# A change to a kernel

A Trainium2 kernel in Tile. Each change is traced through the code before it is run; then its result is given, and at the end why.

## The inputs

From the reference program:

~~~python
D_MODEL = 2048
BATCH = 1
SEQ = 256
DEPTH = 2
W_CONV = D_MODEL // 2
HEAD_DIM = 64
N_Q_HEADS = (D_MODEL // 2) // HEAD_DIM
N_KV_HEADS = N_Q_HEADS // 4
GQA_GROUP = N_Q_HEADS // N_KV_HEADS
W_ATT = N_Q_HEADS * HEAD_DIM
W_KV = N_KV_HEADS * HEAD_DIM
W_MIX = W_CONV + W_ATT
IN_SPLITS = [W_CONV, W_CONV, W_CONV, W_ATT, W_KV, W_KV, W_ATT]
W_IN = sum(IN_SPLITS)
CONV_WIDTH = 31
CONV_PAD = CONV_WIDTH // 2
WINDOW = 128
BLK = 128
NUM_BUCKETS = 32
MAX_DISTANCE = 128
PLE_DIM = 256
EPS = 1e-6
NEG = -1e30
kernel_name = "hybrid_conv_swa_parallel_encoder"
_drawn_inputs = setup_inputs
def setup_inputs(seed: int = 0) -> dict:
    key = jax.random.key(seed)
    ks = jax.random.split(key, 16)
    f32 = jnp.float32
    nrm = lambda k, shp, s: (jax.random.normal(k, shp, f32) * s)
    return {
        "x": nrm(ks[0], (BATCH, SEQ, D_MODEL), 1.0),
        "p": nrm(ks[1], (DEPTH, BATCH, SEQ, PLE_DIM), 1.0),
        "norm_g": 1.0 + nrm(ks[2], (DEPTH, D_MODEL), 0.02),
        "w_in": nrm(ks[3], (DEPTH, D_MODEL, W_IN), D_MODEL ** -0.5),
        "conv_w": nrm(ks[4], (DEPTH, CONV_WIDTH, W_CONV), CONV_WIDTH ** -0.5),
        "conv_b": nrm(ks[5], (DEPTH, W_CONV), 0.02),
        "cln_g": 1.0 + nrm(ks[6], (DEPTH, W_CONV), 0.02),
        "cln_b": nrm(ks[7], (DEPTH, W_CONV), 0.02),
        "sink": nrm(ks[8], (DEPTH, N_Q_HEADS), 0.5),
        "rel_bias": nrm(ks[9], (NUM_BUCKETS, N_Q_HEADS), 0.5),
        "w_out": nrm(ks[10], (DEPTH, W_MIX, D_MODEL), W_MIX ** -0.5),
        "w_pe": nrm(ks[11], (DEPTH, PLE_DIM, D_MODEL), PLE_DIM ** -0.5),
        "pe_g": 1.0 + nrm(ks[12], (DEPTH, D_MODEL), 0.02),
        "w_pg": nrm(ks[13], (DEPTH, D_MODEL, D_MODEL), D_MODEL ** -0.5),
        "final_g": 1.0 + nrm(ks[14], (D_MODEL,), 0.02),
    }
def setup_inputs(seed=0):
    import zlib
    import numpy as np
    out = dict(_drawn_inputs(seed))
    spreads = {}
    factors = {'norm_g': 6.237,
     'conv_b': 4.911,
     'cln_g': 8.0,
     'cln_b': 8.0,
     'sink': 8.0,
     'pe_g': 23.48,
     'final_g': 7.728}
    for name, (base, spread) in spreads.items():
        noise = np.random.default_rng([zlib.crc32(name.encode()), seed]).standard_normal(out[name].shape)
        drawn = base * np.exp(spread * noise) if base else spread * noise
        out[name] = __import__('jax').numpy.asarray(drawn.astype(out[name].dtype))
    for name, factor in factors.items():
        out[name] = (out[name] * factor).astype(out[name].dtype)
    return out
~~~

## The kernel

This version passes the check below. Lines that stand in the diff are not repeated here, as marked.

~~~python
from contextlib import ExitStack
import numpy as np
import concourse.bass as bass
import concourse.tile as tile
from concourse import mybir
from concourse.masks import make_identity
from concourse._compat import with_exitstack
F32 = mybir.dt.float32
F32R = mybir.dt.float32r
AF = mybir.ActivationFunctionType
ALU = mybir.AluOpType
PSUM = bass.MemoryType.PSUM
DRAM = bass.MemoryType.DRAM
P = 128
D = 2048
S = 256
DEPTH = 2
KT = D // P
W_CONV = 1024
NCT = W_CONV // P
HD = 64
NQ = 16
NKV = 4
W_ATT = NQ * HD
W_KV = NKV * HD
TAPS = 31
PAD = TAPS // 2
PLE = 256
EPS = 1e-6
NEG = -1e30
NUM_BUCKETS = 32
MAX_DISTANCE = 128
WINDOW = 128
NREL = 2 * S - 1
HALF = 1024
OFF_VAL, OFF_GLU, OFF_Z = 0, W_CONV, 2 * W_CONV
OFF_Q = 3 * W_CONV
OFF_K = OFF_Q + W_ATT
OFF_V = OFF_K + W_KV
# ... lines 40 to 45 stand in the diff
def backwards(a):
    (ps, pn), (st, n) = a.ap
    return bass.AP(a.tensor, a.offset + st * (n - 1), [[ps, pn], [-st, n]])
def tile_cols(j):
    return np.arange(j * P, (j + 1) * P)
def weight_halves():
    out = []
# ... lines 53 to 73 stand in the diff
        out.append(("w_out", tile_cols(j), 0, 8))
    for j in range(NB_FIRST, KT):
        out.append(("w_out", tile_cols(j), 8, 8))
        out.append(("w_out", tile_cols(j), 0, 8))
    for j in range(KT):
        std("w_pg", tile_cols(j))
    return out
HALVES = weight_halves()
NHALF = len(HALVES)
NCHUNK = NHALF // 2
PW = 16 + TAPS * NCT + 3 * NCT + 16
PO_G, PO_CW, PO_CB, PO_LG, PO_LB, PO_PE = 0, 16, 16 + TAPS * NCT, 16 + (TAPS + 1) * NCT, 16 + (TAPS + 2) * NCT, 16 + (TAPS + 3) * NCT
# ... lines 86 to 94 stand in the diff
    dram = ctx.enter_context(tc.tile_pool(name="dram", bufs=1, space=DRAM))
    def bigt(name, dt=F32):
# ... lines 97 to 104 stand in the diff
        r = wraw.tile([P, 2, HALF], F32, tag="raw", name=f"raw{c}")
        nc.sync.dma_start(r.rearrange("p a b -> p (a b)"), wst[c])
        raws[c] = r
    def split(h):
        raw = raws[h // 2][:, h % 2, :]
        hi = wspl.tile([P, HALF], F32R, tag="hi", name=f"hi{h}")
        lo = wspl.tile([P, HALF], F32R, tag="lo", name=f"lo{h}")
# ... lines 112 to 148 stand in the diff
    make_identity(nc, ident)
    ones = cst.tile([P, P], F32, name="ones")
    nc.vector.memset(ones, 1.0)
    mhalf = cst.tile([P, 2], F32, name="mhalf")
    nc.vector.memset(mhalf, -0.5)
# ... lines 154 to 174 stand in the diff
        t = wk.tile([P, 2, 3 * P], F32, name=f"bias{i}", tag="bias", bufs=2)
        base = fscr[2 * i:2 * i + 2, :]
# ... lines 177 to 211 stand in the diff
        return a.unsqueeze(1).broadcast_to([P, 2, S])
    def mm3(o, wh, wl, xh, xl, start, stop):
        nc.tensor.matmul(o, wh, xh, start=start, stop=False, skip_group_check=True)
        nc.tensor.matmul(o, wh, xl, start=False, stop=False, skip_group_check=True)
        nc.tensor.matmul(o, wl, xh, start=False, stop=stop, skip_group_check=True)
# ... lines 217 to 232 stand in the diff
            step(b[:, x, :], X, x == 0, False)
            step(b[:, x, :], X, False, True)
        return b
# ... lines 236 to 274 stand in the diff
                if s == 0:
                    continue
                lo_, hi_ = max(0, -s), min(S, S - s)
# ... lines 278 to 300 stand in the diff
            Cursor.h += 1
            hi, lo = (x.rearrange("p (k c) -> p k c", k=4) for x in get(n))
            for kk in range(4):
                k = 4 * q + kk
                for b in range(2):
                    xh, xl = (hg[x][k // 8][:, k % 8, b * P:(b + 1) * P] for x in range(2))
                    o = vb[b][:, 0, :]
                    nc.tensor.matmul(o, xh, hi[:, kk, :], start=(k == 0), stop=False)
                    nc.tensor.matmul(o, xl, hi[:, kk, :], start=False, stop=False)
                    nc.tensor.matmul(o, xh, lo[:, kk, :], start=False, stop=(k == KT - 1))
# ... lines 311 to 368 stand in the diff
                for hh in range(2):
# ... lines 370 to 392 stand in the diff
            for t in range(NCT):
                nc.tensor.matmul(mb[:, 0, :], ones, acc[:, t, :], start=(t == 0), stop=(t == NCT - 1))
            mu = wk.tile([P, S], F32, name="mu", tag="mu", bufs=1)
# ... lines 396 to 479 stand in the diff
                resid(j - 1, ob[j // 2])
        for j in range(NB_FIRST, KT, 2):
            b = bank(f"o{l}_{j}")
            for x in range(2):
# ... lines 484 to 521 stand in the diff
    ret = (rel > 0).astype(np.int32) * half
    n = np.abs(rel)
    max_exact = half // 2
    large = max_exact + (np.log(np.maximum(n, 1) / max_exact) / np.log(MAX_DISTANCE / max_exact)
                         * (half - max_exact)).astype(np.int32)
    large = np.minimum(large, half - 1)
    return ret + np.where(n < max_exact, n, large), n <= WINDOW
def band_onehot():
    b, band = buckets()
    m = np.zeros((NUM_BUCKETS + 1, NREL), np.float32)
    m[np.where(band, b, NUM_BUCKETS), np.arange(NREL)] = -1.0
    return np.ascontiguousarray(m[:, ::-1])
def rows(v):
    return np.asarray(v).reshape(-1, P).T
def pack(inputs):
    x, p = (np.asarray(inputs[k]) for k in ("x", "p"))
    W = {k: np.asarray(inputs[k]) for k in ("w_in", "w_out", "w_pg", "w_pe")}
    perm = np.concatenate([np.arange(W_CONV)] + [W_CONV + head_cols(i) for i in range(8)])
    W["w_out"] = W["w_out"][:, perm, :]
    wst = np.empty((DEPTH * NCHUNK, P, 2, HALF), np.float32)
    for l in range(DEPTH):
        for n, (name, cols, k0, nk) in enumerate(HALVES):
            w = W[name][l]
            if name == "w_pe":
                w = w[:, cols * 512:(cols + 1) * 512].reshape(2, P, 4, P).transpose(1, 2, 0, 3)
            else:
                w = w[k0 * P:(k0 + nk) * P][:, cols].reshape(nk, P, len(cols)).transpose(1, 0, 2)
            c = l * NHALF + n
            wst[c // 2, :, c % 2, :] = w.reshape(P, HALF)
    heads = np.array(PAIRS).reshape(-1)
    par = []
    for l in range(DEPTH):
        cw = np.asarray(inputs["conv_w"])[l].reshape(TAPS, NCT, P).transpose(2, 1, 0).reshape(P, -1)
        par += [rows(inputs["norm_g"][l]), cw, rows(inputs["conv_b"][l]), rows(inputs["cln_g"][l]),
                rows(inputs["cln_b"][l]), rows(inputs["pe_g"][l])]
    par.append(rows(inputs["final_g"]))
    return {
        "xT": np.ascontiguousarray(x[0].T.reshape(KT, P, S).transpose(1, 0, 2)),
        "pT": np.ascontiguousarray(p[:, 0].transpose(0, 2, 1).reshape(DEPTH, 2, P, S).transpose(0, 2, 1, 3)),
        "wst": wst.reshape(DEPTH * NCHUNK, P, 2 * HALF),
        "par": np.ascontiguousarray(np.concatenate(par, axis=1)),
        "relb": np.ascontiguousarray(np.asarray(inputs["rel_bias"])[:, heads]),
        "sinkp": np.ascontiguousarray(np.asarray(inputs["sink"])[:, heads].reshape(-1)),
        "onehot": band_onehot(),
    }
def kernel(**inputs):
    import concourse.bacc as _bacc
    from concourse.bass_utils import run_bass_kernel_spmd as _run
    nc = _bacc.Bacc("TRN2", target_bir_lowering=False, num_devices=1)
    arrays, args = {}, []
    for name, a in pack(inputs).items():
        arrays[f"in_{name}"] = a
        args.append(nc.dram_tensor(f"in_{name}", a.shape, mybir.dt.from_np(a.dtype), kind="ExternalInput").ap())
    args.append(nc.dram_tensor("out_t", (P, KT, S), F32, kind="ExternalOutput").ap())
    with tile.TileContext(nc) as tc:
        trunk_kernel(tc, *args)
    r = _run(nc, [arrays], core_ids=[0])
    o = np.asarray(r.results[0]["out_t"])
    return np.ascontiguousarray(o.transpose(2, 1, 0).reshape(1, S, D))
~~~

## The check

Each version is built for the chip and then run in the instruction-level simulator with its race detector on. The run must end, and the outputs must be finite and agree with the reference within bounds. A version can fail by a data race, a semaphore race, a deadlock, NaN or inf, wrong values, a read of memory that it has not written, or a refusal by the build. The simulator fills memory that was never written with NaN and refuses most reads of bytes that still belong to an earlier tile. Tile gives a tile its slot at its first write; tiles of one tag take their slots in the order in which the code first writes them, while other ready work may be reordered; a deadlock over slots is found when the kernel is built.

## Change 1, to the kernel above

~~~diff
--- before.py
+++ after.py
@@ -40,6 +40,11 @@
 OFF_BZ = OFF_V + W_KV
 PAIRS = [(8 * t + i, 8 * t + 4 + i) for t in range(2) for i in range(4)]
 NB_FIRST = 14
+NSPL = 5
+MAN = 'DVE,PE,Activation'
+NWARM = 4
+QQ = ((5, 6), (2, 3))
+FIRST_TILES = [(0, 1)] + [(t,) for t in range(2, NCT)]
 def head_cols(i):
     a, b = PAIRS[i]
     return np.concatenate([np.arange(a * HD, (a + 1) * HD), np.arange(b * HD, (b + 1) * HD)])
@@ -53,21 +58,23 @@
     def std(name, cols):
         out.append((name, cols, 0, 8))
         out.append((name, cols, 8, 8))
-    for t in range(NCT):
-        std("w_in", OFF_VAL + tile_cols(t))
-        std("w_in", OFF_GLU + tile_cols(t))
+    for q in range(4):
+        out.append(("w_pe", q, 0, 2))
+    for ts in FIRST_TILES:
+        for k0 in (0, 8):
+            for t in ts:
+                for off in (OFF_VAL, OFF_GLU):
+                    out.append(("w_in", off + tile_cols(t), k0, 8))
     for t in range(2):
         std("w_in", OFF_K + tile_cols(t))
     for q in range(4):
         out.append(("w_in", OFF_V + np.arange(W_KV), 4 * q, 4))
-    for i in range(8):
-        std("w_in", OFF_BZ + head_cols(i))
-    for i in range(8):
-        std("w_in", OFF_Q + head_cols(i))
+    for i in range(0, 8, 2):
+        for off in (OFF_BZ, OFF_Q):
+            for x in range(2):
+                std("w_in", off + head_cols(i + x))
     for t in range(NCT):
         std("w_in", OFF_Z + tile_cols(t))
-    for q in range(4):
-        out.append(("w_pe", q, 0, 2))
     for j in range(NB_FIRST):
         out.append(("w_out", tile_cols(j), 8, 8))
     for j in range(NB_FIRST):
@@ -86,9 +93,12 @@
 @with_exitstack
 def trunk_kernel(ctx: ExitStack, tc: tile.TileContext, xT, pT, wst, par, relb, sinkp, onehot, out):
     nc = tc.nc
-    big = ctx.enter_context(tc.tile_pool(name="big", bufs=12))
+    ET = mybir.EngineType
+    if MAN:
+        ctx.enter_context(tc.manual_schedule(engines={getattr(ET, x) for x in MAN.split(",")}))
+    big = ctx.enter_context(tc.tile_pool(name="big", bufs=10))
     wraw = ctx.enter_context(tc.tile_pool(name="wraw", bufs=3))
-    wspl = ctx.enter_context(tc.tile_pool(name="wspl", bufs=4))
+    wspl = ctx.enter_context(tc.tile_pool(name="wspl", bufs=NSPL))
     cst = ctx.enter_context(tc.tile_pool(name="cst", bufs=1))
     wk = ctx.enter_context(tc.tile_pool(name="wk", bufs=2))
     ps = ctx.enter_context(tc.tile_pool(name="ps", bufs=8, space=PSUM))
@@ -97,8 +107,8 @@
         return big.tile([P, 8, S], dt, tag="big", name=name)
     def bank(name):
         return ps.tile([P, 2, S], F32, tag="ps", name=name)
-    LD, LS = 3, 3
-    state = {"raw": -1, "spl": -1}
+    LD, LS = 3, NSPL - 1
+    state = {"raw": -1, "spl": 3, "credit": 0.0}
     raws, spl = {}, {}
     TOT = NHALF * DEPTH
     def load(c):
@@ -112,37 +122,82 @@
         nc.scalar.copy(hi, raw)
         nc.vector.tensor_sub(lo, raw, hi.bitcast(F32))
         spl[h] = (hi, lo)
-    def get(h):
-        while state["spl"] < min(h + LS, TOT - 1):
+    def ahead(h):
+        while state["spl"] < min(h, TOT - 1):
             n = state["spl"] + 1
             while state["raw"] < min(n // 2 + LD - 1, TOT // 2 - 1):
                 state["raw"] += 1
                 load(state["raw"])
-            split(n)
+            if HALVES[n % NHALF][0] != "w_pe":
+                split(n)
             state["spl"] = n
+    def get(h):
+        r = h % NHALF
+        if r < 12:
+            ahead(h + (r | 1) + 2 - r)
+        else:
+            ahead(h - r + NHALF + 5 if r + LS >= NHALF else h + LS)
         return spl.pop(h)
     conv_q, side = [], []
-    def pump(taps=4):
-        while taps > 0 and conv_q:
+    RATES = (3.3, 2.6, 3.3)
+    def pump(taps=None):
+        taps = RATES[(Cursor.h % NHALF > 4 + 32 + 8 + 12) + (Cursor.h % NHALF > 4 + 32 + 8 + 32 + 4)] if taps is None else taps
+        state["credit"] += taps
+        while state["credit"] >= 1 and conv_q:
+            g = conv_q.pop(0)
             try:
-                next(conv_q[0])
-                taps -= 1
+                next(g)
+                state["credit"] -= 1
+                conv_q.insert(1, g)
             except StopIteration:
-                conv_q.pop(0)
+                pass
+        if not conv_q:
+            state["credit"] = 0.0
         for g in list(side):
             try:
                 next(g)
             except StopIteration:
                 side.remove(g)
+    def later(f, *args):
+        def g():
+            f(*args)
+            return
+            yield
+        side.append(g())
+    def wait(n):
+        for _ in range(n):
+            yield
     def drain():
         while conv_q or side:
             pump(64)
+    zeros = wk.tile([P, S], F32, name="zeros", tag="sq", bufs=3)
+    nc.vector.memset(zeros, 0.0)
+    wb = bank("warm")
+    for _ in range(NWARM):
+        nc.tensor.matmul(wb[:, 0, :], zeros[:, 0:P], zeros, start=True, stop=True)
+    def load_p(l):
+        pf = wk.tile([P, 2, S], F32, name=f"p{l}", tag="v", bufs=1)
+        (nc.sync if l == 0 else nc.gpsimd).dma_start(pf, pT[l])
+        return pf
+    def load_half(c, x):
+        if x == 0:
+            raws[c] = wraw.tile([P, 2, HALF], F32, tag="raw", name=f"raw{c}")
+        nc.sync.dma_start(raws[c][:, x, :], wst[c, :, x * HALF:(x + 1) * HALF])
+    def load_x(k):
+        nc.sync.dma_start(h[k // 8][:, k % 8:k % 8 + 4, :], xT[:, k:k + 4, :])
     h = [bigt(f"x{i}") for i in range(2)]
-    for i in range(2):
-        for q in range(2):
-            nc.scalar.dma_start(h[i][:, 4 * q:4 * q + 4, :], xT[:, 8 * i + 4 * q:8 * i + 4 * q + 4, :])
+    pf = load_p(0)
+    load_half(0, 0)
+    load_x(0)
+    load_half(0, 1)
+    load_x(4)
+    load_half(1, 0)
+    load_x(8)
+    load_x(12)
+    load_half(1, 1)
+    state["raw"] = 1
     pars = cst.tile([P, DEPTH * PW + 16], F32, name="pars")
-    nc.scalar.dma_start(pars, par)
+    nc.sync.dma_start(pars, par)
     def pcol(l, o):
         return pars[:, l * PW + o:l * PW + o + 1]
     ident = cst.tile([P, P], F32, name="ident")
@@ -154,21 +209,22 @@
     relt = cst.tile([NUM_BUCKETS + 1, NQ], F32, name="relt")
     nc.vector.memset(relt[NUM_BUCKETS:NUM_BUCKETS + 1, :], NEG)
     nc.gpsimd.dma_start(relt[0:NUM_BUCKETS, :], relb)
-    oh = wk.tile([NUM_BUCKETS + 1, NREL], F32, name="oh", tag="sq")
+    oh = wk.tile([NUM_BUCKETS + 1, NREL], F32, name="oh", tag="sq", bufs=3)
     nc.gpsimd.dma_start(oh, onehot)
     sinkt = cst.tile([P, DEPTH * NQ], F32, name="sinkt")
     nc.gpsimd.dma_start(sinkt, sinkp.partition_broadcast(P))
     nsink = cst.tile([P, DEPTH * NQ], F32, name="nsink")
-    nc.vector.tensor_scalar(nsink, sinkt, -1.0, None, ALU.mult)
     kpad = [[cst.tile([P, 2, S], F32R, name=f"kpad{t}{x}") for x in "hl"] for t in range(2)]
     for t in range(2):
         for k in kpad[t]:
             nc.gpsimd.memset(k.bitcast(F32), 0.0)
     fscr = dram.tile([NQ, 512], F32, name="fscr")
+    hscr = dram.tile([P, KT, S], F32, name="hscr")
     def bias_prep():
+        nc.vector.tensor_scalar(nsink, sinkt, -1.0, None, ALU.mult)
         b = bank("fps").rearrange("p a b -> p (a b)")
         nc.tensor.matmul(b[0:NQ, 0:NREL], relt, oh, start=True, stop=True)
-        fs = wk.tile([NQ, NREL], F32, name="fs", tag="sq")
+        fs = wk.tile([NQ, NREL], F32, name="fs", tag="sq", bufs=3)
         nc.vector.tensor_copy(fs, b[0:NQ, 0:NREL])
         nc.gpsimd.dma_start(fscr[:, 0:NREL], fs)
     def load_bias(i):
@@ -177,35 +233,39 @@
         src = bass.AP(base.tensor, base.offset, [[1, P], [512, 2], [1, 3 * P]])
         nc.gpsimd.dma_start(t, src)
         return t
-    def rstd(acc_halves, dim, name, bcast=True):
-        res = {}
-        def run():
-            c = bank(name + "c")
-            n = len(acc_halves)
-            for b in range(2):
-                for x, a in enumerate(acc_halves):
-                    nc.tensor.matmul(c[:, 0, b:b + 1], a[:, b * P:(b + 1) * P], ones[:, 0:1],
-                                     start=(x == 0 and b == 0), stop=(x == n - 1), skip_group_check=True)
-            v = wk.tile([P, 2], F32, name=name + "v", tag="rv")
-            nc.vector.tensor_scalar(v, c[:, 0, 0:2], 1.0 / dim, EPS, ALU.mult, ALU.add)
-            col = wk.tile([P, 2], F32, name=name + "col", tag="rcol")
-            nc.gpsimd.tensor_tensor(col, v, mhalf, ALU.pow)
-            res["col"] = col
-            dg = wk.tile([P, 2, P], F32, name=name + "dg", tag="rdg", bufs=1)
-            for b in range(2):
-                nc.vector.tensor_scalar(dg[:, b, :], ident, col[:, b:b + 1], None, ALU.mult)
-            yield
-            bb = bank(name + "b")
-            nc.tensor.matmul(bb[:, 0, :], ones, dg.rearrange("p a b -> p (a b)"), start=True, stop=True)
-            rb = wk.tile([P, S], F32, name=name + "rb", tag="rb")
-            nc.scalar.copy(rb, bb[:, 0, :])
-            res["b"] = rb
-        return run(), res
+    def rstd_col(parts, dim, name):
+        c = bank(name + "c")
+        for b in range(2):
+            for x, a in enumerate(parts):
+                nc.tensor.matmul(c[:, 0, b:b + 1], a[:, b * P:(b + 1) * P], ones[:, 0:1],
+                                 start=(x == 0 and b == 0), stop=(x == len(parts) - 1), skip_group_check=True)
+        v = wk.tile([P, 2], F32, name=name + "v", tag="rv")
+        nc.vector.tensor_scalar(v, c[:, 0, 0:2], 1.0 / dim, EPS, ALU.mult, ALU.add)
+        col = wk.tile([P, 2], F32, name=name + "col", tag="rcol")
+        nc.gpsimd.tensor_tensor(col, v, mhalf, ALU.pow)
+        dg = wk.tile([P, 2, P], F32, name=name + "dg", tag="rdg", bufs=1)
+        for b in range(2):
+            nc.vector.tensor_scalar(dg[:, b, :], ident, col[:, b:b + 1], None, ALU.mult)
+        return dg
+    def rstd_row(dg, name, tag="rb", copy=True):
+        bb = bank(name + "b")
+        nc.tensor.matmul(bb[:, 0, :], ones, dg.rearrange("p a b -> p (a b)"), start=True, stop=True)
+        if not copy:
+            return bb[:, 0, :]
+        rb = wk.tile([P, S], F32, name=name + "rb", tag=tag, bufs=1)
+        nc.scalar.copy(rb, bb[:, 0, :])
+        return rb
+    def fold(a):
+        t = wk.tile([P, S], F32, name="fold", tag="sg")
+        nc.vector.tensor_add(t, a[:, 0, :], a[:, 1, :])
+        return t
+    def halves_of(a):
+        return [a[:, 0, :], a[:, 1, :]]
     def square_acc(acc, src, first, eng=None):
         if first:
             nc.scalar.activation(acc, src, AF.Square)
             return
-        sq = wk.tile([P, 2, S], F32, name="sq", tag="sq")
+        sq = wk.tile([P, 2, S], F32, name="sq", tag="sq", bufs=3)
         nc.scalar.activation(sq, src, AF.Square)
         (eng or nc.gpsimd).tensor_add(acc, acc, sq)
     def bcast2(a):
@@ -217,16 +277,20 @@
     class Cursor:
         h = 0
     def step(o, X, start, stop):
-        n = Cursor.h
-        Cursor.h += 1
-        name, _, k0, nk = HALVES[n % NHALF]
-        hi, lo = get(n)
-        hi, lo = (a.rearrange("p (k c) -> p k c", k=nk) for a in (hi, lo))
+        steps([o], X, [start], stop)
+    def steps(os, X, starts, stop):
+        parts = []
+        for _ in os:
+            name, _, k0, nk = HALVES[Cursor.h % NHALF]
+            parts.append([a.rearrange("p (k c) -> p k c", k=nk) for a in get(Cursor.h)])
+            Cursor.h += 1
         for kk in range(nk):
             k = k0 + kk
-            mm3(o, hi[:, kk, :], lo[:, kk, :], X[0][k // 8][:, k % 8, :], X[1][k // 8][:, k % 8, :],
-                start and kk == 0, stop and kk == nk - 1)
-        pump()
+            for o, (hi, lo), start in zip(os, parts, starts):
+                mm3(o, hi[:, kk, :], lo[:, kk, :], X[0][k // 8][:, k % 8, :], X[1][k // 8][:, k % 8, :],
+                    start and kk == 0, stop and kk == nk - 1)
+        for _ in os:
+            pump()
     def pair(X, name):
         b = bank(name)
         for x in range(2):
@@ -236,39 +300,84 @@
     def hilo(hi, lo, src):
         nc.scalar.copy(hi, src)
         nc.vector.tensor_sub(lo, src, hi.bitcast(F32))
-    hg = ([bigt(f"hgh{i}", F32R) for i in range(2)], [bigt(f"hgl{i}", F32R) for i in range(2)])
     hacc = wk.tile([P, 2, S], F32, name="hacc", tag="hacc")
-    def scaled(l, k0, HG):
-        for k in (k0, k0 + 1):
-            g = pcol(l, PO_G + k) if l < DEPTH else pars[:, DEPTH * PW + k:DEPTH * PW + k + 1]
-            s, a, b = h[k // 8][:, k % 8, :], HG[0][k // 8][:, k % 8, :], HG[1][k // 8][:, k % 8, :]
-            nc.scalar.activation(a, s, AF.Copy, scale=g)
-            nc.vector.scalar_tensor_tensor(b, s, g, a.bitcast(F32), ALU.mult, ALU.subtract)
-    get_first = True
-    for k in range(0, KT, 2):
-        scaled(0, k, hg)
-    def x_stats():
-        for k in range(0, KT, 2):
-            square_acc(hacc, h[k // 8][:, k % 8:k % 8 + 2, :], k == 0)
-            if k % 4 == 2:
+    for l in range(DEPTH):
+        e = [bigt(f"e{l}_{i}") for i in range(2)]
+        eacc = wk.tile([P, 2, S], F32, name="eacc", tag="hacc")
+        hg = ([], [])
+        rbs, subs = [], []
+        def operand(k, l=l, h=h, hg=hg):
+            i, kk = k // 8, k % 8
+            if kk == 0:
+                hg[0].append(bigt(f"hgh{l}_{i}", F32R))
+                hg[1].append(bigt(f"hgl{l}_{i}", F32R))
+            rb = rbs[0]
+            s = wk.tile([P, 2, S], F32, name="hn", tag="u", bufs=3)
+            for x in range(2):
+                nc.vector.scalar_tensor_tensor(s[:, x, :], h[i][:, kk + x, :], pcol(l, PO_G + k + x), rb,
+                                               ALU.mult, ALU.mult)
+            hi, lo = (x[i][:, kk:kk + 2, :] for x in hg)
+            nc.scalar.copy(hi, s)
+            return lambda: nc.vector.tensor_sub(lo, s, hi.bitcast(F32))
+        def operands(k, n):
+            for k in range(k, k + 2 * n, 2):
+                subs.append(operand(k))
+                if len(subs) > 1:
+                    subs.pop(0)()
+        for q in range(4):
+            n = Cursor.h
+            Cursor.h += 1
+            raw = raws[n // 2][:, n % 2, :].rearrange("p (j k c) -> p j k c", j=4, k=2)
+            for jj in range(0, 4, 2):
+                j = 4 * q + jj
+                b = bank("e")
+                for x in range(2):
+                    for k in range(2):
+                        nc.tensor.matmul(b[:, x, :], raw[:, jj + x, k, :], pf[:, k, :], start=x == 0 and k == 0,
+                                         stop=k == 1, skip_group_check=True)
+                if l == 0 and j // 2 < 4:
+                    for k in (4 * (j // 2), 4 * (j // 2) + 2):
+                        square_acc(hacc, h[k // 8][:, k % 8:k % 8 + 2, :], k == 0, nc.vector)
+                if l == 0 and j // 2 == 4:
+                    hsum = fold(hacc)
+                if j // 2 == QQ[l][0]:
+                    dg = rstd_col([hsum], D, f"rh{l}")
+                    ahead(Cursor.h - 1 - q + 5)
+                if j // 2 == QQ[l][1]:
+                    rbs.append(rstd_row(dg, f"rh{l}", copy=False))
+                if QQ[l][1] <= j // 2 <= QQ[l][1] + 1:
+                    operands(4 * (j // 2 - QQ[l][1]), 2)
+                nc.scalar.copy(e[j // 8][:, j % 8:j % 8 + 2, :], b)
+            pump()
+        subs.pop(0)()
+        ahead(Cursor.h + 3)
+        hsrc = xT if l == 0 else hscr
+        def embed(l=l, eacc=eacc, e=e):
+            if l == 0:
+                yield from wait(3)
+                bias_prep()
+            for j in range(0, KT, 2):
+                yield from wait(2)
+                square_acc(eacc, e[j // 8][:, j % 8:j % 8 + 2, :], j == 0)
+            yield from wait(3)
+            dg = rstd_col(halves_of(eacc), D, f"re{l}")
+            yield from wait(2)
+            eb = rstd_row(dg, f"re{l}", "reb")
+            yield from wait(50)
+            while not state["enorm"]:
                 yield
-    for l in range(DEPTH):
+            for j in range(KT):
+                d = e[j // 8][:, j % 8, :]
+                nc.vector.scalar_tensor_tensor(d, d, pcol(l, PO_PE + j), eb, ALU.mult, ALU.mult)
+                yield
+        state["enorm"] = False
+        engen = embed()
+        side.append(engen)
         a = bigt(f"a{l}")
         acc = bigt(f"acc{l}")
-        zb = None
-        rgen, rres = rstd([hacc[:, 0, :], hacc[:, 1, :]], D, f"rh{l}")
-        def stats(l=l, rgen=rgen):
-            if l == 0:
-                yield from x_stats()
-                bias_prep()
-                yield
-            yield
-            yield from rgen
-        sgen = stats()
-        side.append(sgen)
         def conv(t, l=l, a=a, acc=acc):
             w = lambda k: pcol(l, PO_CW + t * TAPS + k)
-            nc.vector.tensor_scalar(acc[:, t, :], a[:, t, :], w(PAD), pcol(l, PO_CB + t), ALU.mult, ALU.add)
+            nc.scalar.activation(acc[:, t, :], a[:, t, :], AF.Identity, bias=pcol(l, PO_CB + t), scale=w(PAD))
             yield
             for k in range(TAPS):
                 s = k - PAD
@@ -278,23 +387,32 @@
                 nc.vector.scalar_tensor_tensor(acc[:, t, lo_:hi_], a[:, t, lo_ + s:hi_ + s], w(k),
                                                acc[:, t, lo_:hi_], ALU.mult, ALU.add)
                 yield
-        for t in range(NCT):
-            b = pair(hg, f"ag{l}_{t}")
-            while "b" not in rres:
-                next(sgen, None)
-            u = wk.tile([P, 2, S], F32, name=f"u{l}_{t}", tag="u")
-            nc.vector.tensor_mul(u, b, bcast2(rres["b"]))
-            nc.scalar.activation(u[:, 1, :], u[:, 1, :], AF.Sigmoid)
-            nc.vector.tensor_mul(a[:, t, :], u[:, 0, :], u[:, 1, :])
+        def glu(t, b):
+            u = wk.tile([P, S], F32, name=f"u{l}_{t}", tag="sg")
+            nc.scalar.activation(u, b[:, 1, :], AF.Sigmoid)
+            nc.vector.tensor_mul(a[:, t, :], b[:, 0, :], u)
             conv_q.append(conv(t))
-        rb = rres["b"]
+        for ts in FIRST_TILES:
+            bs = [bank(f"ag{l}_{t}") for t in ts]
+            for n in range(2):
+                for t, b in zip(ts, bs):
+                    if len(ts) > 1:
+                        steps([b[:, 0, :], b[:, 1, :]], hg, [n == 0, False], n == 1)
+                        if n == 0:
+                            operands(8 + 4 * t, 2)
+                            if t == 1:
+                                subs.pop(0)()
+                    else:
+                        for x in range(2):
+                            step(b[:, x, :], hg, n == 0 and x == 0, n == 1)
+                    if n == 1:
+                        glu(t, b)
         b = pair(hg, f"k{l}")
-        kf = wk.tile([P, 2, S], F32, name=f"kf{l}", tag="u")
-        nc.vector.tensor_mul(kf, b, bcast2(rb))
-        for t in range(2):
-            for hh in range(2):
-                r = slice(hh * HD, (hh + 1) * HD)
-                hilo(kpad[t][0][r, hh, :], kpad[t][1][r, hh, :], kf[r, t, :])
+        quads = [(t, hh, slice(hh * HD, (hh + 1) * HD)) for t in range(2) for hh in range(2)]
+        for t, hh, r in quads:
+            nc.scalar.copy(kpad[t][0][r, hh, :], b[r, t, :])
+        for t, hh, r in quads:
+            nc.vector.tensor_sub(kpad[t][1][r, hh, :], b[r, t, :], kpad[t][0][r, hh, :].bitcast(F32))
         vb = [bank(f"v{l}_{b}") for b in range(2)]
         for q in range(4):
             n = Cursor.h
@@ -311,58 +429,57 @@
             pump()
         v = wk.tile([P, 2, W_KV], F32, name=f"v{l}", tag="v", bufs=1)
         for b in range(2):
-            nc.scalar.activation(v[:, b, :], vb[b][:, 0, :], AF.Copy, scale=rres["col"][:, b:b + 1])
+            nc.scalar.copy(v[:, b, :], vb[b][:, 0, :])
         zb = bigt(f"zb{l}")
-        for i in range(0, 8, 2):
-            b = pair(hg, f"zb{l}_{i}")
-            nc.vector.tensor_mul(zb[:, i:i + 2, :], b, bcast2(rb))
-            nc.scalar.activation(zb[:, i:i + 2, :], zb[:, i:i + 2, :], AF.Silu)
-        yb = (bigt(f"ybh{l}", F32R), bigt(f"ybl{l}", F32R))
-        def attention(i, qh, ql, l=l, v=v, zb=zb, yb=yb):
+        def attention(i, qh, ql, after, l=l, v=v, zb=zb):
             t = i // 4
+            yield from wait(after)
             bias = load_bias(i)
             yield
-            s = [None, None]
             nm = wk.tile([P, 2, 2], F32, name="nm", tag="nm")
             den = wk.tile([P, 2, 2], F32, name="den", tag="den")
+            es = wk.tile([P, 2, 2], F32, name="es", tag="es")
+            sk = sinkt[:, l * NQ + 2 * i:l * NQ + 2 * i + 2].unsqueeze(1).broadcast_to([P, 2, 2])
+            each = [(b, hh) for b in range(2) for hh in range(2)]
+            o = []
             for b in range(2):
-                o = bank("sc")
-                of = o.rearrange("p a b -> p (a b)")
+                o.append(bank("sc"))
+                of = o[b].rearrange("p a b -> p (a b)")
                 qs = slice(b * P, (b + 1) * P)
                 kh, kl = (x.rearrange("p a b -> p (a b)") for x in kpad[t])
                 nc.tensor.matmul(of, qh[:, qs], kh, start=True, stop=False)
                 nc.tensor.matmul(of, ql[:, qs], kh, start=False, stop=False)
                 nc.tensor.matmul(of, qh[:, qs], kl, start=False, stop=True)
-                s[b] = wk.tile([P, 2, S], F32, name="s", tag="s")
-                for hh in range(2):
-                    c = l * NQ + 2 * i + hh
-                    nc.vector.tensor_tensor_reduce(
-                        out=s[b][:, hh, :], in0=o[:, hh, :], in1=backwards(bias[:, hh, b * P:b * P + S]),
-                        scale=1.0, scalar=nsink[:, c:c + 1], op0=ALU.add, op1=ALU.min,
-                        accum_out=nm[:, b, hh:hh + 1])
-                for hh in range(2):
-                    nc.scalar.activation(s[b][:, hh, :], s[b][:, hh, :], AF.Exp, bias=nm[:, b, hh:hh + 1],
-                                         scale=-1.0, accum_out=den[:, b, hh:hh + 1])
-            yield
-            es = wk.tile([P, 2, 2], F32, name="es", tag="es")
-            sk = sinkt[:, l * NQ + 2 * i:l * NQ + 2 * i + 2].unsqueeze(1).broadcast_to([P, 2, 2])
+            yield
+            s = [wk.tile([P, 2, S], F32, name="s", tag="s", bufs=4) for b in range(2)]
+            for b, hh in each:
+                c = l * NQ + 2 * i + hh
+                nc.vector.tensor_tensor_reduce(
+                    out=s[b][:, hh, :], in0=o[b][:, hh, :], in1=backwards(bias[:, hh, b * P:b * P + S]),
+                    scale=1.0, scalar=nsink[:, c:c + 1], op0=ALU.add, op1=ALU.min,
+                    accum_out=nm[:, b, hh:hh + 1])
             nc.vector.tensor_add(es, nm, sk)
+            yield
+            for b, hh in each:
+                nc.scalar.activation(s[b][:, hh, :], s[b][:, hh, :], AF.Exp, bias=nm[:, b, hh:hh + 1],
+                                     scale=-1.0, accum_out=den[:, b, hh:hh + 1])
             nc.scalar.activation(es, es, AF.Exp)
+            yield
             nc.vector.tensor_add(den, den, es)
             nc.vector.reciprocal(den, den)
-            for b in range(2):
-                for hh in range(2):
-                    nc.scalar.activation(s[b][:, hh, :], s[b][:, hh, :], AF.Copy, scale=den[:, b, hh:hh + 1])
-            yield
-            pt = []
+            yield
+            for b, hh in each:
+                nc.scalar.activation(s[b][:, hh, :], s[b][:, hh, :], AF.Copy, scale=den[:, b, hh:hh + 1])
+            yield
+            o = [bank("pt") for hh in range(2)]
             for hh in range(2):
-                o = bank("pt")
                 for b in range(2):
                     for kt in range(2):
-                        nc.tensor.transpose(o[:, kt, b * P:(b + 1) * P], s[b][:, hh, kt * P:(kt + 1) * P], ident)
-                x = wk.tile([P, 2, S], F32, name="ptt", tag="ptt")
-                nc.scalar.copy(x, o)
-                pt.append(x)
+                        nc.tensor.transpose(o[hh][:, kt, b * P:(b + 1) * P], s[b][:, hh, kt * P:(kt + 1) * P], ident)
+            yield
+            pt = [wk.tile([P, 2, S], F32, name="ptt", tag="ptt") for hh in range(2)]
+            for hh in range(2):
+                nc.scalar.copy(pt[hh], o[hh])
             yield
             o = bank("av")
             for kt in range(2):
@@ -370,23 +487,22 @@
                     g = 2 * t + hh
                     nc.tensor.matmul(o[hh * HD:(hh + 1) * HD, 0, :], v[:, kt, g * HD:(g + 1) * HD], pt[hh][:, kt, :],
                                      start=(kt == 0), stop=(kt == 1))
-            yf = wk.tile([P, S], F32, name="yf", tag="yf", bufs=1)
-            nc.vector.tensor_mul(yf, o[:, 0, :], zb[:, i, :])
-            hilo(yb[0][:, i, :], yb[1][:, i, :], yf)
+            yield
+            nc.vector.tensor_mul(zb[:, i, :], o[:, 0, :], zb[:, i, :])
         for i in range(0, 8, 2):
+            b = pair(hg, f"zb{l}_{i}")
+            nc.scalar.activation(zb[:, i:i + 2, :], b, AF.Silu)
             b = pair(hg, f"q{l}_{i}")
-            qf = wk.tile([P, 2, S], F32, name="qf", tag="u")
-            nc.vector.scalar_tensor_tensor(qf, b, -(HD ** -0.5), bcast2(rb), ALU.mult, ALU.mult)
             qh = wk.tile([P, 2, S], F32R, name="qh", tag="qh")
             ql = wk.tile([P, 2, S], F32R, name="ql", tag="ql")
-            hilo(qh, ql, qf)
+            nc.scalar.mul(qh, b, -(HD ** -0.5))
+            nc.vector.scalar_tensor_tensor(ql, b, -(HD ** -0.5), qh.bitcast(F32), ALU.mult, ALU.subtract)
             for x in range(2):
-                side.append(attention(i + x, qh[:, x, :], ql[:, x, :]))
+                side.append(attention(i + x, qh[:, x, :], ql[:, x, :], 4 * x))
         za = bigt(f"za{l}")
         for t in range(0, NCT, 2):
             b = pair(hg, f"za{l}_{t}")
-            nc.vector.tensor_mul(za[:, t:t + 2, :], b, bcast2(rb))
-            nc.scalar.activation(za[:, t:t + 2, :], za[:, t:t + 2, :], AF.Silu)
+            nc.scalar.activation(za[:, t:t + 2, :], b, AF.Silu)
         ya = (bigt(f"yah{l}", F32R), bigt(f"yal{l}", F32R))
         def lnorm(l=l, acc=acc, za=za, ya=ya):
             mb = bank("mean")
@@ -396,84 +512,74 @@
             nc.scalar.mul(mu, mb[:, 0, :], 1.0 / W_CONV)
             yield
             vacc = wk.tile([P, 2, S], F32, name="vacc", tag="hacc")
-            for t in range(0, NCT, 2):
-                nc.vector.tensor_sub(acc[:, t:t + 2, :], acc[:, t:t + 2, :], bcast2(mu))
-                square_acc(vacc, acc[:, t:t + 2, :], t == 0)
-            yield
-            g, r = rstd([vacc[:, 0, :], vacc[:, 1, :]], W_CONV, "rv")
-            yield from g
-            yield
-            for t in range(0, NCT, 2):
-                q = acc[:, t:t + 2, :]
-                nc.vector.tensor_mul(q, q, bcast2(r["b"]))
-                for x in range(2):
-                    nc.scalar.activation(acc[:, t + x, :], acc[:, t + x, :], AF.Silu, bias=pcol(l, PO_LB + t + x),
-                                         scale=pcol(l, PO_LG + t + x))
-                nc.vector.tensor_mul(q, q, za[:, t:t + 2, :])
-                hilo(ya[0][:, t:t + 2, :], ya[1][:, t:t + 2, :], q)
-                if t % 4 == 2:
+            q = [acc[:, t:t + 2, :] for t in range(0, NCT, 2)]
+            for t in range(4):
+                nc.vector.tensor_sub(q[t], q[t], bcast2(mu))
+                square_acc(vacc, q[t], t == 0, nc.vector)
+                if t % 2:
                     yield
+            yield
+            dg = rstd_col(halves_of(vacc), W_CONV, f"rv{l}")
+            yield
+            yield
+            rb = rstd_row(dg, f"rv{l}")
+            yield
+            for n in range(7):
+                if n < 4:
+                    nc.vector.tensor_mul(q[n], q[n], bcast2(rb))
+                    for x in range(2):
+                        t = 2 * n + x
+                        nc.scalar.activation(acc[:, t, :], acc[:, t, :], AF.Silu, bias=pcol(l, PO_LB + t),
+                                             scale=pcol(l, PO_LG + t))
+                if 0 <= n - 1 < 4:
+                    t = n - 1
+                    nc.vector.tensor_mul(q[t], q[t], za[:, 2 * t:2 * t + 2, :])
+                    nc.scalar.copy(ya[0][:, 2 * t:2 * t + 2, :], q[t])
+                if 0 <= n - 2 < 4:
+                    t = n - 2
+                    nc.vector.tensor_sub(ya[1][:, 2 * t:2 * t + 2, :], q[t], ya[0][:, 2 * t:2 * t + 2, :].bitcast(F32))
+                yield
         while conv_q:
             try:
                 next(conv_q[0])
             except StopIteration:
                 conv_q.pop(0)
+        while any(g.__name__ == "attention" for g in side):
+            pump(0)
+        yb = (bigt(f"ybh{l}", F32R), bigt(f"ybl{l}", F32R))
+        for i in range(0, 8, 2):
+            hilo(yb[0][:, i:i + 2, :], yb[1][:, i:i + 2, :], zb[:, i:i + 2, :])
         lgen = lnorm()
+        next(lgen)
         side.append(lgen)
-        e = [bigt(f"e{l}_{i}") for i in range(2)]
-        pf = wk.tile([P, 2, S], F32, name="pf", tag="u")
-        nc.gpsimd.dma_start(pf, pT[l])
-        ph = wk.tile([P, 2, S], F32R, name="ph", tag="qh")
-        pl = wk.tile([P, 2, S], F32R, name="pl", tag="ql")
-        hilo(ph, pl, pf)
-        eacc = wk.tile([P, 2, S], F32, name="eacc", tag="hacc")
-        for q in range(4):
-            n = Cursor.h
-            Cursor.h += 1
-            hi, lo = (x.rearrange("p (j k c) -> p j k c", j=4, k=2) for x in get(n))
-            for jj in range(0, 4, 2):
-                b = bank("e")
-                for x in range(2):
-                    for k in range(2):
-                        mm3(b[:, x, :], hi[:, jj + x, k, :], lo[:, jj + x, k, :], ph[:, k, :], pl[:, k, :],
-                            x == 0 and k == 0, k == 1)
-                j = 4 * q + jj
-                d = e[j // 8][:, j % 8:j % 8 + 2, :]
-                nc.scalar.copy(d, b)
-                square_acc(eacc, d, j == 0)
-            pump()
-        egen, eres = rstd([eacc[:, 0, :], eacc[:, 1, :]], D, f"re{l}")
-        def enorm(l=l, e=e, egen=egen, eres=eres):
-            yield
-            yield from egen
-            yield
-            for j in range(KT):
-                d = e[j // 8][:, j % 8, :]
-                nc.vector.scalar_tensor_tensor(d, d, pcol(l, PO_PE + j), eres["b"], ALU.mult, ALU.mult)
-                if j % 2:
-                    yield
-        side.append(enorm())
         Y = ([ya[0], yb[0]], [ya[1], yb[1]])
-        h1 = ([None, None], [None, None])
         ob = [bank(f"o{l}_{j}") for j in range(NB_FIRST // 2)]
         for j in range(NB_FIRST):
-            if j == 0:
-                while any(True for g in side if g.__name__ == "attention"):
-                    pump(0)
             step(ob[j // 2][:, j % 2, :], Y, j % 2 == 0, False)
-        if l == 1:
-            pass
-        hN = h
-        def resid(j, b):
-            i = j // 8
-            if h1[0][i] is None:
-                h1[0][i] = bigt(f"h1h{l}_{i}", F32R)
-                h1[1][i] = bigt(f"h1l{l}_{i}", F32R)
-            d = hN[i][:, j % 8:j % 8 + 2, :]
-            nc.vector.tensor_add(d, b, d)
-            hilo(h1[0][i][:, j % 8:j % 8 + 2, :], h1[1][i][:, j % 8:j % 8 + 2, :], d)
         while lgen in side:
             pump(0)
+        h1 = ([], [])
+        def load_h(j):
+            t = wk.tile([P, 2, S], F32, name="hx", tag="u", bufs=3)
+            nc.gpsimd.dma_start(t, hsrc[:, j:j + 2, :])
+            return t
+        hx = [load_h(j) for j in (0, 2)]
+        def resid(j, b, h1=h1, l=l):
+            if j + 4 < KT:
+                hx.append(load_h(j + 4))
+            i = j // 8
+            if i == len(h1[0]):
+                h1[0].append(bigt(f"h1h{l}_{i}", F32R))
+                h1[1].append(bigt(f"h1l{l}_{i}", F32R))
+            d = hx.pop(0)
+            nc.vector.tensor_add(d, b, d)
+            hi, lo = (x[i][:, j % 8:j % 8 + 2, :] for x in h1)
+            nc.scalar.copy(hi, d)
+            sub = lambda: nc.vector.tensor_sub(lo, d, hi.bitcast(F32))
+            if j < KT - 2:
+                later(sub)
+            else:
+                sub()
         for j in range(NB_FIRST):
             step(ob[j // 2][:, j % 2, :], Y, False, True)
             if j % 2:
@@ -484,38 +590,51 @@
                 step(b[:, x, :], Y, x == 0, False)
                 step(b[:, x, :], Y, False, True)
             resid(j, b)
-        drain()
         hacc = wk.tile([P, 2, S], F32, name="hacc", tag="hacc")
         last = l == DEPTH - 1
-        nhg = ([bigt(f"nhgh{l}_{i}", F32 if last else F32R) for i in range(2)],
-               None if last else [bigt(f"nhgl{l}_{i}", F32R) for i in range(2)])
+        og = []
+        if not last:
+            pf = load_p(l + 1)
+        def gate(j, b):
+            i, jj = j // 8, j % 8
+            hh, hl = (x[i][:, jj:jj + 2, :].bitcast(F32) for x in h1)
+            hs = wk.tile([P, 2, S], F32, name="hs", tag="u", bufs=3)
+            nc.vector.tensor_add(hs, hh, hl)
+            sg = wk.tile([P, 2, S], F32, name="sg", tag="sq", bufs=3)
+            nc.scalar.activation(sg, b, AF.Sigmoid)
+            d = e[i][:, jj:jj + 2, :]
+            nc.vector.tensor_mul(d, d, sg)
+            nc.vector.tensor_add(d, d, hs)
+            if j < KT - 2:
+                square_acc(hacc, d, j == 0)
+            else:
+                sq = wk.tile([P, 2, S], F32, name="sq", tag="sq", bufs=3)
+                nc.scalar.activation(sq, d, AF.Square)
+                sq = fold(sq)
+                nc.vector.tensor_add(hsum, hsum, sq)
+            if last:
+                if jj == 0:
+                    og.append(bigt(f"og{i}"))
+                for x in range(2):
+                    nc.scalar.activation(og[i][:, jj + x, :], e[i][:, jj + x, :], AF.Copy,
+                                         scale=pars[:, DEPTH * PW + j + x:DEPTH * PW + j + x + 1])
+            elif jj == 6:
+                nc.gpsimd.dma_start(hscr[:, 8 * i:8 * i + 8, :], e[i])
+        state["enorm"] = True
+        next(engen)
+        next(engen)
         for j in range(0, KT, 2):
             b = pair(h1, f"g{l}_{j}")
-            sg = wk.tile([P, 2, S], F32, name="sg", tag="u")
-            nc.scalar.activation(sg, b, AF.Sigmoid)
-            i, jj = j // 8, j % 8
-            nc.vector.tensor_mul(sg, sg, e[i][:, jj:jj + 2, :])
-            d = h[i][:, jj:jj + 2, :]
-            nc.vector.tensor_add(d, d, sg)
-            square_acc(hacc, d, j == 0)
-            if last:
-                for x in range(2):
-                    nc.scalar.activation(nhg[0][i][:, jj + x, :], h[i][:, jj + x, :], AF.Copy,
-                                         scale=pars[:, DEPTH * PW + j + x:DEPTH * PW + j + x + 1])
-            else:
-                scaled(l + 1, j, nhg)
+            if j == KT - 2:
+                hsum = fold(hacc)
+            gate(j, b)
         drain()
-        hg = nhg
-    fgen, fres = rstd([hacc[:, 0, :], hacc[:, 1, :]], D, "rf")
-    for _ in fgen:
-        pass
-    for q in range(4):
-        for x in range(0, 4, 2):
-            j = 4 * q + x
-            d = hg[0][j // 8][:, j % 8:j % 8 + 2, :]
-            nc.vector.tensor_mul(d, d, bcast2(fres["b"]))
-        j = 4 * q
-        nc.sync.dma_start(out[:, j:j + 4, :], hg[0][j // 8][:, j % 8:j % 8 + 4, :])
+        h = e
+    rb = rstd_row(rstd_col([hsum], D, "rf"), "rf", copy=False)
+    for j in range(0, KT, 2):
+        d = og[j // 8][:, j % 8:j % 8 + 2, :]
+        nc.vector.tensor_mul(d, d, bcast2(rb))
+        nc.sync.dma_start(out[:, j:j + 2, :], d)
 def buckets():
     rel = np.arange(-(S - 1), S)
     half = NUM_BUCKETS // 2
~~~

### Trace

1. Hunks in order.
 - Constants: `NSPL`, `MAN`, `NWARM`, `QQ`, `FIRST_TILES`.
 - `weight_halves`: `w_pe` first, tiles 0 and 1 interleaved, BZ and Q interleaved.
 - Pools: `big` 12 to 10, `wspl` 4 to 5, manual order on DVE, PE and Activation.
 - `ahead`/`get`/`pump`: split lookahead, raw loads, conv rate.
 - Prologue: warm matmuls, `pf` in tag "v", loads moved to sync, `hscr` in DRAM.
 - `rstd_col`, `rstd_row`, `fold`; tags "rb", "reb", "rdg", "sg".
 - `steps`; the embedding loop moved to the front with `operand`; `embed`; `glu`; direct K, V, Q.
 - Attention in finer stages; `lnorm`; `resid` with reloaded h; `gate`; the tail.

2. Does SBUF hold it?
 - `big`: 10·8192 = 81920. `wraw`: 3·8192 = 24576. `wspl`: 2·5·4096 = 40960.
 - `cst`: pars 624·4 = 2496, ident and ones 1024, mhalf 32, relt 64, sinkt and nsink 256, kpad 8192; together 12064.
 - `wk`: bias 6144, sq 6144, v 2048, u 6144, hacc 4096, sg 2048, rb+reb+rdg+mu 4096, s 8192, ptt 4096, qh+ql 8192, five small tags 320; together 51520.
 - Total 211040. The Trainium skill's SBUF page gives about 208 KiB usable. It fits with about 1,800 spare.

3. Does the stream order match consumption?
 - Halves 0..3 are `w_pe`, read from `raws[n // 2]` without a split.
 - Halves 4..7 are t0 value, t0 gate, t1 value, t1 gate at k0=0, and 8..11 the same at k0=8. The code runs `for n`, then `for t`, then `steps` over value and gate: equal.
 - For t≥2, value then gate per k0 matches `for x in range(2)`.
 - zb pair i, then q pair i, each eat four `std` halves per the new BZ/Q loop. `pack` reads the same `HALVES`.

4. Split slots, five of each of "hi" and "lo".
 - The state starts at 3. At q=2, `ahead(Cursor.h - 1 - q + 5)` = 5 splits halves 4 and 5; after the loop `ahead(Cursor.h + 3)` = 7, four live.
 - r=8 reaches 11, r=11 reaches 13, r=12 reaches 16: five live.
 - At r=NHALF-4, `h - r + NHALF + 5` adds next-layer halves 4 and 5, so six are live in code order before the matmuls of NHALF-4. Does the in-order Activation queue then deadlock?
 - The sixth copy waits for the PE to finish half NHALF-4. Those matmuls need their own splits, h1 and a bank freed by an earlier reader, all issued earlier. The wait goes one way only, so there is no cycle.

5. Raw slots, three.
 - That same call loads chunks NCHUNK+3 and NCHUNK+4, which wait for the w_pe chunks NCHUNK and NCHUNK+1, used by next-layer matmuls. The splits need chunk NCHUNK+2, already placed.
 - Could the stalled sync queue block something those matmuls need? Their `pf` comes by `(nc.sync if l == 0 else nc.gpsimd)`, so on gpsimd in layer 1; the output DMAs are at the end. Closed by that line.
 - In layer 0, chunks 0 and 1 come by `load_half`, with `state["raw"] = 1`.

6. `big` lifetimes, ten slots.
 - Layer 0: x 2, e 2, hg 4 make 8, before a and acc. zb comes after `operands(12, 2)`, the last read of x; za follows: nine live.
 - yb is written after all hg readers were emitted, then ya takes two more hg slots. Then e, acc, za, ya, yb, and h1 after lnorm: at most nine.
 - Layer 1 writes e with at most the old e and the first hg pair live. og meets e and h1: eight.

7. Shared `wk` tags.
 - "sq": `oh` is held until `bias_prep`, while seven squares come first. The remaining slots rotate, since Tile takes slots from a free pool; zeros leaves after the warm matmuls.
 - "v": `pf` is last read in the e loop, v is written later, and the next `load_p` follows attention.
 - "sg": hsum is read by `rstd_col` before any `glu`; at the layer end hsum and the second fold use two slots.
 - "u": hx runs two ahead, and each `later(sub)` runs in a pump before the fourth load needs a slot.

8. PSUM, eight banks.
 - `rbs[0]` stays in PSUM through `operands`; with two ag banks, `fps` and the embed banks it remains under eight.
 - Attention pair members are offset by four pumps: at pump 7, pt 2 and sc 2 plus the main bank.
 - In the first w_out pass ob holds seven; the mean bank was emitted earlier by `next(lgen)`, and rvc and rvb use the eighth in turn, each freed by an earlier-emitted reader.

9. Accumulation flags. A bank holds two column halves, with `start` only on the first matmul: `[n == 0, False]`. The Trainium skill's PSUM page says first_mm clears the written bits of the whole bank on the quadrants the matmul writes, here all four, and a later matmul on clear bits overwrites, so the second half starts fresh. `rstd_col` and the e loop start once per bank too.

10. Is every operand written before it is read?
 - Layer 0: `operands` at j//2 = 6 and 7 make k 0..7; after the first k0=0 pass of t0 and t1 come 8..15, and the final `subs.pop(0)()` precedes n=1. Layer 1 with (2, 3) does the same earlier.
 - hacc: four groups cover k 0..14 before `fold` at 4 and `rstd_col` at 5.
 - `nsink` and `fscr` are written in `bias_prep`, about four pumps in, long before attention.
 - h1 lo: resid(12)'s sub runs in the o14 pumps, and j=14 subtracts at once.
 - `hscr`: both halves stored at jj == 6 after their adds, read in layer 1 as `hsrc`.

11. Does `embed` scale e before `gate`? It needs under 80 pumps to reach the `enorm` wait; 88 steps precede w_out. Then two `next(engen)` do j=0 and 1, and each pair adds four, so pair n has 2+4(n+1) ≥ 2n+2 done.

12. Values. `operand` folds g·rstd into hg, so K, V, Q and the gates drop rb consistently. `gate` rebuilds h1 as hi+lo and adds e·sigmoid. qh and ql split -(1/8)·q. `lnorm` stages mul, Silu, za, copy and subtract one n apart, and `while lgen in side` ends before ya is read.

13. Operand legality. New VectorE reads such as `kpad` minus and `bcast2(rb)` take one PSUM tensor each; GpSimd touches only SBUF. F32 matmuls of raw with pf pair equal dtypes.

14. No fault stands. The riskiest accesses are the six-live split at the layer seam, closed because what the matmuls of NHALF-4 need is issued earlier, and the SBUF margin of about 1,800 bytes. The builder's treatment of `manual_schedule` is not shown. The forecast is a pass.

Verdict before the run: it passes the check (chance of passing: 77 in 100).

### Result

The version passed the check.

## Why change 1 passed

A near version read memory that it had not written, or went out of bounds:

~~~text
RuntimeError: Attempt to read data for sbuf tensor hgl0_0_223 (id: 47) accessed memory that's uninitialized
~~~

From that version to this one:

~~~diff
--- before.py
+++ after.py
@@ -350,4 +350,5 @@
                 nc.scalar.copy(e[j // 8][:, j % 8:j % 8 + 2, :], b)
             pump()
+        subs.pop(0)()
         ahead(Cursor.h + 3)
         hsrc = xT if l == 0 else hscr
~~~

`operands` delays each residual subtraction by one pair: it appends `operand(k)` and runs `subs.pop(0)()` only once `len(subs) > 1`. In layer 0, `QQ[0]` makes pairs 0 and 2 at `j // 2 == 6`, then 4 and 6 at 7. When the embedding loop ends, the lo parts of pairs 0, 2 and 4 have been issued, but the subtraction for pair 6 (columns 6 and 7 of `hgl0_0`) is still pending.

The next consumer is `steps` for tile 0 at `k0` = 0, whose `mm3` reads `X[1][0][:, kk, :]` for `kk` 0 to 7. The `subs.pop(0)()` after the loop puts the subtraction ahead of those matmuls.

The near version differs by that one line. There the pending closure would run only in `operands(8 + 4 * t, 2)`, which is called after the first matmuls. The message names `hgl0_0_223` as uninitialized, which fits; it does not name the reader, likely the `wh, xl` matmul.

The deciding rule comes from the code and the message: a matmul issued ahead of the only writer of its operand has no earlier write to wait for. Layer 1 would leave the same pair pending; not run.

On a chip. No chip run of this version is shown, and a pass in the simulator leaves that open.

The trace in hindsight. The forecast was right. Step 10 asked the deciding question, but it closed it with "the final `subs.pop(0)()` precedes n=1", which protects pair 14; it never named the pop after the embedding loop, which protects pair 6.

Two counts in step 6 are false. "za follows: nine live": e 2, hg 4, a, acc, zb and za make ten, because conv steps that read `a` are still queued in `conv_q` when za is first written. "at most nine": e 2, ya 2, yb 2 and h1 4 make ten during `resid`. Both fit the ten slots.

The pass settles the SBUF total and the split seam for this build and simulator. Step 14 left `manual_schedule` unseen.

To carry over. When a change delays a write by queueing a closure, list what is still queued at the end of each producing loop, and check that it is run before the first instruction that reads those columns is issued.
